# A change to a kernel

A Trainium2 kernel in Tile for eight cores. Each change is traced through the code before it is run; then its result is given, and at the end why.

## The inputs

From the reference program:

~~~python
D_MODEL = 1024
BATCH = 1
SEQ = 512
DEPTH = 1
HEAD_DIM = 64
ATT_Q_HEADS = 8
ATT_KV_HEADS = 2
ATT_GROUP = ATT_Q_HEADS // ATT_KV_HEADS
WINDOW = 128
ROPE_THETA = 10000.0
SGU_HEADS = 8
SGU_CHUNK = 128
ATT_WIDTH = ATT_Q_HEADS * HEAD_DIM
KV_WIDTH = ATT_KV_HEADS * HEAD_DIM
SGU_WIDTH = SGU_HEADS * HEAD_DIM
MIX_WIDTH = ATT_WIDTH + SGU_WIDTH
IN_COLS = ATT_WIDTH + 2 * KV_WIDTH + 2 * SGU_WIDTH
SPLITS = (ATT_WIDTH, ATT_WIDTH + KV_WIDTH, ATT_WIDTH + 2 * KV_WIDTH,
          ATT_WIDTH + 2 * KV_WIDTH + SGU_WIDTH)
PEER_HEADS = 8
PEER_N_KEYS = 128
PEER_N_EXPERTS = PEER_N_KEYS * PEER_N_KEYS
PEER_TOPK = 16
PEER_QDIM = 256
PEER_TOKEN_BLOCK = 128
EPS = 1e-6
kernel_name = "hybrid_sgu_swa_sink_peer_block"
_drawn_inputs = setup_float32
def setup_float32(seed: int = 0) -> dict:
    key = jax.random.key(0)
    ks = jax.random.split(key, 24)
    f32 = jnp.float32
    L, D = DEPTH, D_MODEL
    nrm = lambda k, shape, s: jax.random.normal(k, shape, f32) * s
    gain = lambda k, shape: 1.0 + 0.05 * jax.random.normal(k, shape, f32)
    return {
        "x": jax.random.normal(ks[0], (BATCH, SEQ, D), f32),
        "c": jax.random.normal(ks[1], (BATCH, D), f32),
        "w_ada": nrm(ks[2], (L, D, 6 * D), 0.5 * D ** -0.5),
        "b_ada": nrm(ks[3], (L, 6 * D), 0.02),
        "g_pre_mix": gain(ks[4], (L, D)),
        "g_post_mix": gain(ks[5], (L, D)),
        "g_pre_ffn": gain(ks[6], (L, D)),
        "g_post_ffn": gain(ks[7], (L, D)),
        "w_in": nrm(ks[8], (L, D, IN_COLS), D ** -0.5),
        "w_s": nrm(ks[9], (L, SGU_HEADS, SGU_CHUNK, SGU_CHUNK), SGU_CHUNK ** -0.5),
        "b_s": 1.0 + nrm(ks[10], (L, SGU_HEADS, SGU_CHUNK), 0.02),
        "sgu_ln_g": gain(ks[11], (L, SGU_HEADS, HEAD_DIM)),
        "sgu_ln_b": nrm(ks[12], (L, SGU_HEADS, HEAD_DIM), 0.02),
        "sinks": nrm(ks[13], (L, ATT_Q_HEADS), 0.5),
        "g_att_out": gain(ks[14], (L, ATT_WIDTH)),
        "g_sgu_out": gain(ks[15], (L, SGU_WIDTH)),
        "w_out": nrm(ks[16], (L, MIX_WIDTH, D), MIX_WIDTH ** -0.5),
        "w_query": nrm(ks[17], (L, D, PEER_HEADS * PEER_QDIM), D ** -0.5),
        "sub_keys": nrm(ks[18], (L, PEER_HEADS, 2, PEER_N_KEYS, PEER_QDIM // 2), (PEER_QDIM // 2) ** -0.5),
        "expert_down": nrm(ks[19], (L, PEER_N_EXPERTS, D), D ** -0.5),
        "expert_up": nrm(ks[20], (L, PEER_N_EXPERTS, D), PEER_HEADS ** -0.5),
    }
def setup_float32(seed=0):
    import zlib
    import numpy as np
    out = dict(_drawn_inputs(seed))
    spreads = {}
    factors = {'g_post_ffn': 4.131, 'b_s': 3.058, 'sgu_ln_b': 3.895, 'sinks': 7.413}
    for name, (base, spread) in spreads.items():
        noise = np.random.default_rng([zlib.crc32(name.encode()), seed]).standard_normal(out[name].shape)
        drawn = base * np.exp(spread * noise) if base else spread * noise
        out[name] = __import__('jax').numpy.asarray(drawn.astype(out[name].dtype))
    for name, factor in factors.items():
        out[name] = (out[name] * factor).astype(out[name].dtype)
    return out
def setup_inputs():
    return {k: jnp.asarray(v).astype(jnp.bfloat16) for k, v in setup_float32(0).items()}
~~~

## The kernel

This version passes the check below.

~~~python
import numpy as np
from contextlib import ExitStack
import concourse.bass as bass
from concourse import mybir
from concourse.kernels.custom_comms.mesh import tile_mesh_allgather_device, tile_mesh_alltoall_device
BF = mybir.dt.bfloat16
F32 = mybir.dt.float32
F16 = mybir.dt.float16
U32 = mybir.dt.uint32
ALU = mybir.AluOpType
AF = mybir.ActivationFunctionType
AX = mybir.AxisListType
ET = mybir.EngineType
GRP = [list(range(8))]
EPS = 1e-6
def input_shard_spec():
    e = ("core_a", "core_b", "hbm")
    return {
        "w_ada": (None, e, None),
        "c": (None, e),
        "w_s": (None, e, None, None),
        "b_s": (None, e, None),
        "sgu_ln_g": (None, e, None),
        "sgu_ln_b": (None, e, None),
        "sinks": (None, e),
        "expert_down": (None, e, None),
        "expert_up": (None, e, None),
    }
def _const_f32():
    inv = 10000.0 ** (-np.arange(32, dtype=np.float32) / 32)
    ang = np.arange(512, dtype=np.float32)[:, None] * inv[None, :].astype(np.float32)
    cs = np.stack([np.cos(ang), np.sin(ang)], 1).astype(np.float32)
    return cs.reshape(4, 128, 2, 32).transpose(1, 2, 0, 3).reshape(128, 256)
def _const_bf():
    ident = np.eye(128, dtype=np.float32)
    iota = np.broadcast_to(np.arange(128, dtype=np.float32), (128, 128))
    q = np.arange(128)[:, None]
    k = np.arange(256)[None, :] - 128
    diff = q - k
    valid = (diff >= 0) & (diff < 128)
    m1 = np.where(valid, 0.0, -1e30)
    m0 = np.where(valid & (k >= 0), 0.0, -1e30)
    triu = (np.arange(128)[:, None] <= np.arange(128)[None, :]).astype(np.float32)
    bones = np.zeros((128, 128), np.float32)
    bones[:64, :64] = 1.0 / 512
    bones[64:, 64:] = 1.0 / 512
    ones = np.full((128, 128), 1.0 / 1024, np.float32)
    sel = np.zeros((128, 16), np.float32)
    sel[np.arange(128), np.arange(128) % 16] = 1.0
    return np.concatenate([ident, iota, triu, bones, ones, sel, m0, m1, m1], axis=1)
def kernel(tc, ins, outs):
    with tc.manual_schedule(engines={ET.PE, ET.Activation, ET.DVE, ET.SP}):
        _body(tc, ins, outs)
def _body(tc, ins, outs):
    import ml_dtypes
    nc = tc.nc
    V, S, P, T = nc.vector, nc.scalar, nc.gpsimd, nc.tensor
    SP = nc.sync
    cf_d = nc.inline_tensor(_const_f32(), name="cf_tab")
    cb_d = nc.inline_tensor(_const_bf().astype(ml_dtypes.bfloat16), name="cb_tab")
    e1d = nc.dram_tensor("e1d", [8, 64, 128], F32)
    NM2 = 10
    NW4 = 24
    with ExitStack() as ctx:
        cp = ctx.enter_context(tc.sbuf_pool(name="cp", bufs=1))
        wp = ctx.enter_context(tc.sbuf_pool(name="wp", bufs=1))
        pt = ctx.enter_context(tc.psum_pool(name="pt", bufs=2))
        pb = ctx.enter_context(tc.psum_pool(name="pb", bufs=2))
        mctx = ExitStack()
        pm = mctx.enter_context(tc.psum_pool(name="pm", bufs=1))
        def w4(shape, dt, name):
            return wp.tile(shape, dt, name=name, tag="w4", bufs=NW4)
        def m2(shape, dt, name):
            return wp.tile(shape, dt, name=name, tag="m2", bufs=NM2)
        def m1_(shape, dt, name):
            return wp.tile(shape, dt, name=name, tag="m1", bufs=7)
        def bank(shape, dt=F32, name="bk"):
            return pb.tile(shape, dt, name=name, tag="b")
        def tbank(shape, dt=F32, name="tk"):
            return pt.tile(shape, dt, name=name, tag="t")
        gtile = cp.tile([1, 16], F32, name="gtile")
        gate_n = [0]
        def gate(src):
            j = gate_n[0]
            gate_n[0] += 1
            SP.dma_start(out=gtile[0:1, j:j + 1], in_=src)
        pid = SP.partition_id()
        vpid = V.partition_id()
        NCB = 128 * 5 + 16 + 768
        rows = cp.tile([96, 128], BF, name="rows")
        cb = cp.tile([128, NCB], BF, name="cb")
        cf = cp.tile([128, 256], F32, name="cf")
        wadv = ins["w_ada"][0]
        P.dma_start(out=cb[:, 0:656], in_=cb_d[:, 0:656])
        P.dma_start(out=rows[0:48, :], in_=ins["b_ada"][0].rearrange("(r c) -> r c", c=128))
        cpt = cp.tile([128, 1], BF, name="cpt")
        S.dma_start(out=cpt[:], in_=ins["c"][0].unsqueeze(1))
        wada1 = w4([128, 2048], BF, "wada1")
        S.dma_start(out=wada1[:], in_=wadv[:, 0:2048])
        xall = wp.tile([128, 4, 1024], BF, name="xall", tag="xall", bufs=1)
        for hf in range(2):
            S.dma_start(out=xall[:, 2 * hf:2 * hf + 2], in_=ins["x"][0].rearrange("(b p) d -> p b d", p=128)[:, 2 * hf:2 * hf + 2])
        xt = [xall[:, b] for b in range(4)]
        win = wp.tile([128, 8, 320], BF, name="win")
        wv = ins["w_in"][0].rearrange("(k p) c -> p k c", p=128)
        def ld_win(j, b):
            off = (pid // 4) * 64 + b if j in (1, 2) else pid * 64 + b
            SP.dma_start(out=win[:, :, j * 64:(j + 1) * 64], in_=wv[:, :, bass.ds(off, 64)])
        for i, nm in enumerate(("g_pre_mix", "g_post_mix", "g_pre_ffn", "g_post_ffn")):
            P.dma_start(out=rows[48 + 8 * i:56 + 8 * i, :], in_=ins[nm][0].rearrange("(r c) -> r c", c=128))
        P.dma_start(out=rows[80:88, 0:64], in_=ins["g_att_out"][0].rearrange("(r c) -> r c", c=64))
        P.dma_start(out=rows[80:88, 64:128], in_=ins["g_sgu_out"][0].rearrange("(r c) -> r c", c=64))
        identb = cb[:, 0:128]
        iota = cb[:, 128:256]
        triu = cb[:, 256:384]
        bones = cb[:, 384:512]
        onesb = cb[:, 512:640]
        sel16 = cb[:, 640:656]
        masks = [cb[:, 656:1168], cb[:, 912:1424]]
        epst = cp.tile([128, 1], F32, name="epst")
        mh = cp.tile([128, 4], F32, name="mh")
        dm = cp.tile([128, 2], F32, name="dm")
        V.memset(epst[:], EPS)
        V.memset(mh[:], -0.5)
        V.memset(dm[:, 0:1], 1.0)
        kT = wp.tile([64, 5, 128], F16, name="kT")
        V.memset(kT[:, 0, :], 0.0)
        def preload(func):
            S.activation(dm[:, 1:2], dm[:, 0:1], func)
        wz = cp.tile([128, 512], BF, name="wz")
        V.memset(wz[:], 0.0)
        def warm(n, where=None):
            t = (where or bank)([128, 512], name="warm")
            for _ in range(n):
                T.matmul(t[:], lhsT=wz[:, 0:128], rhs=wz[:], start=True, stop=True)
        ce = cp.tile([128, 1], F32, name="ce")
        ca = cp.tile([128, 1], F32, name="ca")
        cc = cp.tile([128, 2], F16, name="cc")
        preload(AF.Exp)
        S.activation(ce[:], cpt[:], AF.Exp, scale=-1.0)
        preload(AF.Gelu)
        V.tensor_scalar(ce[:], ce[:], 1.0, None, op0=ALU.add)
        V.reciprocal(ce[:], ce[:])
        V.tensor_tensor(out=ca[:], in0=ce[:], in1=cpt[:], op=ALU.mult)
        V.tensor_copy(cc[:, 0:1], ca[:])
        V.tensor_tensor(out=cc[:, 1:2], in0=ca[:], in1=cc[:, 0:1], op=ALU.subtract)
        def ada(w, n, nm):
            pm_ = tbank([128, n, 2], name="pmod" + nm)
            for f in range(n):
                T.matmul(pm_[:, f, :], lhsT=w[f // 16][:, f % 16 * 128:(f % 16 + 1) * 128], rhs=cc[:], start=True, stop=True)
            mine = cp.tile([128, n], F32, name="mymod" + nm)
            V.tensor_reduce(mine[:], pm_[:], axis=AX.X, op=ALU.add)
            allm = cp.tile([128, 8, n], F32, name="modg" + nm)
            tile_mesh_allgather_device(tc, allm[:], mine[:], "R P F -> S P R F", replica_groups=GRP, stream="ada" + nm)
            return allm, mine
        modg1, mine1 = ada([wada1], 16, "1")
        warm(7)
        gate(mine1[0:1, 0:1])
        for j, b in ((0, 0), (1, 512), (2, 640), (3, 768), (4, 1280)):
            ld_win(j, b)
        SP.dma_start(out=cf[:], in_=cf_d[:])
        SP.dma_start(out=cb[:, 656:1424], in_=cb_d[:, 656:1424])
        wsn = cp.tile([128, 128], BF, name="wsn")
        SP.dma_start(out=wsn[:], in_=ins["w_s"][0, 0])
        bs_b = cp.tile([128, 1], BF, name="bs_b")
        SP.dma_start(out=bs_b[:], in_=ins["b_s"][0, 0].unsqueeze(1))
        lng = cp.tile([128, 64], BF, name="lng")
        lnb = cp.tile([128, 64], BF, name="lnb")
        snk_b = cp.tile([128, 1], BF, name="snk_b")
        SP.dma_start(out=lng[:], in_=ins["sgu_ln_g"][0].to_broadcast([128, 64]))
        SP.dma_start(out=lnb[:], in_=ins["sgu_ln_b"][0].to_broadcast([128, 64]))
        SP.dma_start(out=snk_b[:], in_=ins["sinks"][:, :].to_broadcast([128, 1]))
        edv = ins["expert_down"][0].rearrange("(i j) d -> j i d", j=128)
        ed_st = {}
        def ld_ed(i2):
            ed_st[i2] = w4([128, 2, 1024], BF, f"ed{i2}")
            for a in range(2):
                SP.dma_start(out=ed_st[i2][:, a, :], in_=edv[:, 2 * i2 + a, :])
        edT = {}
        fillq = list(range(16))
        def fill(n, eng, where=None):
            for _ in range(n):
                i = fillq.pop(0)
                if i % 2 == 0:
                    edT[i // 2] = w4([128, 2, 8, 128], BF, f"edT{i // 2}")
                p8 = (where or (tbank if i % 2 else bank))([128, 8, 128], BF, name=f"pe{i}")
                for k in range(8):
                    T.transpose(p8[:, k, :], ed_st[i // 2][:, i % 2, k * 128:(k + 1) * 128], identb)
                d = edT[i // 2][:, i % 2]
                if eng == "V":
                    V.tensor_copy(d, p8[:])
                else:
                    S.copy(d, p8[:])
        def xbank(shape, dt=F32, name="xk"):
            return pm.tile(shape, dt, name=name, tag="fx", bufs=2)
        wada2 = []
        for q in range(2):
            t = w4([128, 2048], BF, f"wada2{q}")
            SP.dma_start(out=t[:], in_=wadv[:, 2048 + q * 2048:4096 + q * 2048])
            wada2.append(t)
        ld_ed(0)
        ld_ed(1)
        ld_ed(2)
        ld_ed(3)
        ld_ed(4)
        wo = []
        def ld_wo(h2_):
            t = w4([128, 2, 1024], BF, f"wo{h2_}")
            for a in range(2):
                SP.dma_start(out=t[a * 64:(a + 1) * 64, :, :],
                             in_=ins["w_out"][0][a * 512 + h2_ * 128:a * 512 + h2_ * 128 + 128, :].rearrange("(h p) d -> p h d", p=64))
            wo.append(t)
        ld_wo(0)
        xT = []
        for half in range(2):
            xT.append(w4([128, 4, 512], BF, f"xT{half}"))
        ss = cp.tile([128, 4], F32, name="ss")
        identf = cp.tile([128, 128], F32, name="identf")
        identh = cp.tile([128, 128], F16, name="identh")
        ii = cp.tile([128, 64], F32, name="ii")
        junk = m2([128, 1024], BF, "junk")
        vT = cp.tile([128, 88], F32, name="vT")
        def rowsT():
            ps = tbank([128, 88], BF, name="pv")
            T.transpose(ps[:], rows[0:88, :], identb[0:88, 0:88])
            V.tensor_copy(vT[:], ps[:])
        def xblock(b):
            S.activation(junk[:], xt[b], AF.Square, accum_out=ss[:, b:b + 1])
            p8 = tbank([128, 8, 128], BF, name=f"px{b}")
            for k in range(8):
                T.transpose(p8[:, k, :], xt[b][:, k * 128:(k + 1) * 128], identb)
            for hf in range(2):
                (S.copy if b == 3 else V.tensor_copy)(xT[hf][:, :, b * 128:(b + 1) * 128], p8[:, hf * 4:hf * 4 + 4, :])
        xblock(0)
        xblock(1)
        rowsT()
        warm(3)
        gpm, gqm, gpf, gqf, gout = (vT[:, 48 + 8 * i:56 + 8 * i] for i in range(5))
        mod1 = cp.tile([128, 16], F32, name="mod1")
        V.tensor_reduce(mod1[:], modg1[:].rearrange("p r f -> p f r"), axis=AX.X, op=ALU.add)
        V.tensor_tensor(out=mod1[:], in0=mod1[:], in1=vT[:, 0:16], op=ALU.add)
        sh1, sc1 = mod1[:, 0:8], mod1[:, 8:16]
        a1 = cp.tile([128, 8], F32, name="a1")
        V.scalar_tensor_tensor(a1[:], sc1, 1.0, gpm, op0=ALU.add, op1=ALU.mult)
        shh = cp.tile([128, 8, 2], F16, name="shh")
        V.tensor_copy(shh[:], sh1.unsqueeze(2).to_broadcast([128, 8, 2]))
        xblock(2)
        xblock(3)
        msq = cp.tile([128, 4], F32, name="msq")
        r = cp.tile([128, 4], F32, name="r")
        V.tensor_scalar(msq[:], ss[:], 1.0 / 1024, EPS, op0=ALU.mult, op1=ALU.add)
        P.tensor_tensor(out=r[:], in0=msq[:], in1=mh[:], op=ALU.pow)
        ctr = cp.tile([128, 4, 32], F32, name="ctr")
        strr = cp.tile([128, 4, 32], F32, name="strr")
        P.tensor_tensor(out=ctr[:], in0=cf[:, 0:128].rearrange("p (b f) -> p b f", b=4), in1=r[:].unsqueeze(2).to_broadcast([128, 4, 32]), op=ALU.mult)
        P.tensor_tensor(out=strr[:], in0=cf[:, 128:256].rearrange("p (b f) -> p b f", b=4), in1=r[:].unsqueeze(2).to_broadcast([128, 4, 32]), op=ALU.mult)
        wd = wp.tile([128, 8, 320], F16, name="wd")
        for k in range(8):
            if k in (2, 5):
                S.activation(wd[:, k, :], win[:, k, :], AF.Copy, scale=a1[:, k:k + 1])
            else:
                V.tensor_scalar(wd[:, k, :], win[:, k, :], a1[:, k:k + 1], None, op0=ALU.mult)
        rin = cp.tile([128, 4], F32, name="rin")
        rin2 = cp.tile([128, 4, 2], F16, name="rin2")
        V.tensor_tensor(out=rin[:], in0=msq[:], in1=r[:], op=ALU.mult)
        V.tensor_copy(identh[:], identb)
        V.tensor_copy(rin2[:, :, 0], rin[:])
        V.tensor_tensor(out=rin2[:, :, 1], in0=rin[:], in1=rin2[:, :, 0], op=ALU.subtract)
        V.tensor_copy(identf[:], identb)
        V.tensor_tensor(out=ii[:], in0=identb[:, 0:64], in1=identb[:, 64:128], op=ALU.add)
        bs = cp.tile([128, 1], F32, name="bs")
        V.tensor_copy(bs[:], bs_b[:])
        ppq = xbank([128, 4, 128], name="ppq")
        ppv = pm.tile([128, 2, 512], F32, name="ppv")
        def pv_(b):
            return ppv[:, b // 2, b % 2 * 192:b % 2 * 192 + 192]
        warm(2)
        pbias = bank([2, 320], name="pbias")
        for k in range(8):
            T.matmul(pbias[:], lhsT=shh[:, k, :], rhs=win[:, k, :], start=(k == 0), stop=(k == 7))
        bias2 = cp.tile([2, 320], F16, name="bias2")
        S.copy(bias2[:], pbias[:])
        prr = bank([2, 4, 128], F16, name="prr")
        rrow = cp.tile([2, 4, 128], F16, name="rrow")
        for k in range(8):
            for b in range(4):
                T.matmul(ppq[:, b, :], lhsT=xT[k // 4][:, k % 4, b * 128:(b + 1) * 128], rhs=wd[:, k, 0:128], start=(k == 0 and b == 0), stop=False)
            if k == 5:
                for b in range(4):
                    T.transpose(prr[:, b, :], rin2[:, b, :], identh[:])
                V.tensor_copy(rrow[:], prr[:])
        for b in range(4):
            T.matmul(ppq[:, b, :], lhsT=rrow[:, b, :], rhs=bias2[:, 0:128], start=False, stop=(b == 3))
        p1 = xbank([128, 128], BF, name="pws")
        T.transpose(p1[:], wsn[:], identb)
        psc = []
        for pr in range(2):
            t = bank([128, 2, 256], name=f"psc{pr}")
            psc.append(t)
            T.matmul(t[:].rearrange("p a k -> p (a k)"), lhsT=identb, rhs=masks[pr], start=True, stop=False)
        t1 = m2([128, 4, 4, 32], F32, "t1")
        t2 = m2([128, 4, 4, 32], F32, "t2")
        qk16 = m1_([128, 4, 128], F16, "qk16")
        def cw_(t, n):
            return t[:].unsqueeze(2).to_broadcast([128, 4, n, 32])
        pq4 = ppq[:].rearrange("p b (g f) -> p b g f", f=32)
        t1a = t1[:].rearrange("p b (h a) f -> p b h a f", h=2)
        t2a = t2[:].rearrange("p b (h a) f -> p b h a f", h=2)
        qka = qk16[:].rearrange("p b (h a f) -> p b h a f", h=2, a=2)
        V.tensor_tensor(out=t1[:], in0=pq4, in1=cw_(ctr, 4), op=ALU.mult)
        V.tensor_tensor(out=t2[:], in0=pq4, in1=cw_(strr, 4), op=ALU.mult)
        V.tensor_tensor(out=qka[:, :, :, 0, :], in0=t1a[:, :, :, 0, :], in1=t2a[:, :, :, 1, :], op=ALU.subtract)
        V.tensor_tensor(out=qka[:, :, :, 1, :], in0=t1a[:, :, :, 1, :], in1=t2a[:, :, :, 0, :], op=ALU.add)
        uv = m2([128, 4, 128], F32, "uv")
        v16 = m1_([128, 4, 64], F16, "v16")
        for k in range(5):
            for b in range(4):
                T.matmul(pv_(b), lhsT=xT[k // 4][:, k % 4, b * 128:(b + 1) * 128], rhs=wd[:, k, 128:320], start=(k == 0 and b % 2 == 0), stop=False)
        pqk = [tbank([64, 4, 128], F16, name=f"pqk{a}") for a in range(2)]
        for a in range(2):
            for b in range(4):
                T.transpose(pqk[a][:, b, :], qk16[:, b, a * 64:(a + 1) * 64], identh[:])
        qT = m1_([64, 4, 128], F16, "qT")
        S.activation(qT[:], pqk[0][:], AF.Copy, scale=0.125)
        V.tensor_copy(kT[:, 1:5, :], pqk[1][:])
        wsT = cp.tile([128, 128], BF, name="wsT")
        V.tensor_tensor(out=wsT[:], in0=p1[:], in1=triu, op=ALU.mult)
        for k in range(5, 8):
            for b in range(4):
                T.matmul(pv_(b), lhsT=xT[k // 4][:, k % 4, b * 128:(b + 1) * 128], rhs=wd[:, k, 128:320], start=(k == 0 and b % 2 == 0), stop=False)
        for b in range(4):
            T.matmul(pv_(b), lhsT=rrow[:, b, :], rhs=bias2[:, 128:320], start=False, stop=(b % 2 == 1))
        for b in range(4):
            S.activation(uv[:, b, :], pv_(b)[:, 64:192], AF.Gelu, scale=r[:, b:b + 1])
        preload(AF.Exp)
        snk = cp.tile([128, 1], F32, name="snk")
        V.tensor_copy(snk[:], snk_b[:])
        p16 = m2([128, 4, 256], F16, "p16")
        den = cp.tile([128, 4], F32, name="den")
        negm = cp.tile([128, 4], F32, name="negm")
        mx = cp.tile([128, 4], F32, name="mx")
        for pr in range(2):
            for a in range(2):
                b = pr * 2 + a
                T.matmul(psc[pr][:, a, :], lhsT=qT[:, b, :], rhs=kT[:, b:b + 2, :].rearrange("p a b -> p (a b)"), start=False, stop=(a == 1))
        for pr in range(2):
            if pr:
                mv = cp.tile([128, 4, 2], F32, name="mv")
                bst = cp.tile([128, 4, 6], F32, name="bst")
                for b in range(4):
                    V.bn_stats(bst[:, b, :], uv[:, b, 64:128])
                for b in range(4):
                    V.bn_aggr(mv[:, b, :], bst[:, b, :])
                rs = cp.tile([128, 4], F32, name="rs")
                V.tensor_scalar(rs[:], mv[:, :, 1], EPS, None, op0=ALU.add)
                P.tensor_tensor(out=rs[:], in0=rs[:], in1=mh[:], op=ALU.pow)
                modg2, mine2 = ada(wada2, 32, "2")
                gate(mine2[0:1, 0:1])
                for h2_ in range(1, 4):
                    ld_wo(h2_)
            V.tensor_reduce(mx[:, 2 * pr:2 * pr + 2], psc[pr][:], axis=AX.X, op=ALU.max)
            V.tensor_scalar(negm[:, 2 * pr:2 * pr + 2], mx[:, 2 * pr:2 * pr + 2], snk[:], -1.0, op0=ALU.max, op1=ALU.mult)
            for a in range(2):
                b = pr * 2 + a
                S.activation(p16[:, b, :], psc[pr][:, a, :], AF.Exp, bias=negm[:, b:b + 1], accum_out=den[:, b:b + 1])
        sk_e = cp.tile([128, 4], F32, name="sk_e")
        S.activation(sk_e[:], negm[:], AF.Exp, bias=snk[:])
        for b in range(4):
            S.activation(v16[:, b, :], pv_(b)[:, 0:64], AF.Copy, scale=r[:, b:b + 1])
        fill(2, "S", xbank)
        vn = m1_([128, 4, 64], F32, "vn")
        vn16 = m1_([128, 4, 64], F16, "vn16")
        for b in range(4):
            V.tensor_scalar(vn[:, b, :], uv[:, b, 64:128], mv[:, b, 0:1], rs[:, b:b + 1], op0=ALU.subtract, op1=ALU.mult)
        V.tensor_tensor(out=vn[:], in0=vn[:], in1=lng[:].unsqueeze(1).to_broadcast([128, 4, 64]), op=ALU.mult)
        V.tensor_tensor(out=vn16[:], in0=vn[:], in1=lnb[:].unsqueeze(1).to_broadcast([128, 4, 64]), op=ALU.add)
        rden = cp.tile([128, 4], F32, name="rden")
        ppt = [bank([128, 4, 128], F16, name=f"ppt{a}") for a in range(2)]
        for b in range(4):
            for a in range(2):
                if b == 0 and a == 0:
                    continue
                T.transpose(ppt[b // 2][:, b % 2 * 2 + a, :], p16[:, b, a * 128:(a + 1) * 128], identh[:])
        pT = m2([128, 8, 128], F16, "pT")
        V.tensor_copy(pT[:, 1:4, :], ppt[0][:, 1:4, :])
        V.tensor_copy(pT[:, 4:8, :], ppt[1][:])
        V.tensor_tensor(out=rden[:], in0=den[:], in1=sk_e[:], op=ALU.add)
        V.reciprocal(rden[:], rden[:])
        pmx = tbank([128, 4, 64], name="pmx")
        T.matmul(pmx[:].rearrange("p a b -> p (a b)"), lhsT=wsT[:], rhs=vn16[:].rearrange("p a b -> p (a b)"), start=True, stop=True)
        patt = bank([128, 4, 64], name="patt")
        for b in range(4):
            T.matmul(patt[:, b, :], lhsT=pT[:, 2 * b + 1, :], rhs=v16[:, b, :], start=True, stop=(b == 0))
            if b:
                T.matmul(patt[:, b, :], lhsT=pT[:, 2 * b, :], rhs=v16[:, b - 1, :], start=False, stop=True)
        as_ = m2([128, 4, 128], F32, "as_")
        V.scalar_tensor_tensor(as_[:, :, 64:128], pmx[:], bs[:], uv[:, :, 0:64], op0=ALU.add, op1=ALU.mult)
        V.tensor_tensor(out=as_[:, :, 0:64], in0=patt[:], in1=rden[:].unsqueeze(2).to_broadcast([128, 4, 64]), op=ALU.mult)
        pas = bank([128, 4, 128], name="pas")
        for b in range(4):
            T.transpose(pas[:, b, :], as_[:, b, :], identf[:])
        ysend = m2([128, 8, 64], F32, "ysend")
        S.copy(ysend[:].rearrange("p s (b t) -> p s b t", b=4), pas[:].rearrange("p b (s t) -> p s b t", s=8))
        preload(AF.Sqrt)
        yT = m2([128, 8, 64], F32, "yT")
        tile_mesh_alltoall_device(tc, yT[:], ysend[:], replica_groups=GRP, stream="mix")
        mctx.close()
        pc = ctx.enter_context(tc.psum_pool(name="pc", bufs=4))
        def cbank(shape, dt=F32, name="bk"):
            return pc.tile(shape, dt, name=name, tag="c")
        gate(ysend[0:1, 0, 0:1])
        wq = []
        wqv = ins["w_query"][0].rearrange("(k p) c -> p k c", p=128)
        def ld_wq(k):
            t = w4([128, 2048], BF, f"wq{k}")
            for a in range(2):
                SP.dma_start(out=t[:, a * 1024:(a + 1) * 1024], in_=wqv[:, k, a * 1024:(a + 1) * 1024])
            wq.append(t)
        for i in range(5, 8):
            ld_ed(i)
        sk = w4([128, 16, 128], BF, "sk")
        SP.dma_start(out=sk[:], in_=ins["sub_keys"][0].rearrange("h p n d -> (h p n) d").rearrange("(q r) d -> q r d", r=16))
        for k in range(8):
            ld_wq(k)
        def bc(v, w=64):
            return v.unsqueeze(2).to_broadcast([128, 8, w])
        def norm_sq(src, name, w=64):
            sq = wp.tile([128, 8, w], BF, name="sq" + name, tag="sq", bufs=2)
            S.activation(sq[:], src, AF.Square)
            return sq
        def norm_sum(sq, ones_l, name, w=64):
            pss = tbank([128, w], name="pss" + name)
            for k in range(8):
                T.matmul(pss[:], lhsT=ones_l, rhs=sq[:, k, :], start=(k == 0), stop=(k == 7))
            rt = cp.tile([128, w], F32, name="rt" + name)
            S.activation(rt[:], pss[:], AF.Sqrt, bias=epst[:])
            V.reciprocal(rt[:], rt[:])
            return rt[:].unsqueeze(1).to_broadcast([128, 8, w])
        fill(1, "S")
        fill(2, "V")
        warm(4, cbank)
        sq = norm_sq(yT[:], "y")
        yg = m2([128, 8, 64], F32, "yg")
        V.tensor_tensor(out=yg[:], in0=yT[:], in1=bc(gout), op=ALU.mult)
        rr = norm_sum(sq, bones, "y")
        yh = m1_([128, 8, 64], F16, "yh")
        V.tensor_tensor(out=yh[:], in0=yg[:], in1=rr, op=ALU.mult)
        mod2 = cp.tile([128, 32], F32, name="mod2")
        V.tensor_reduce(mod2[:], modg2[:].rearrange("p r f -> p f r"), axis=AX.X, op=ALU.add)
        V.tensor_tensor(out=mod2[:], in0=mod2[:], in1=vT[:, 16:48], op=ALU.add)
        gt1, sh2, sc2, gt2 = (mod2[:, 8 * i:8 * i + 8] for i in range(4))
        a2 = cp.tile([128, 8], F32, name="a2")
        V.scalar_tensor_tensor(a2[:], sc2, 1.0, gpf, op0=ALU.add, op1=ALU.mult)
        gg1 = cp.tile([128, 8], F32, name="gg1")
        V.tensor_tensor(out=gg1[:], in0=gt1, in1=gqm, op=ALU.mult)
        gg2 = cp.tile([128, 8], F32, name="gg2")
        V.tensor_tensor(out=gg2[:], in0=gt2, in1=gqf, op=ALU.mult)
        xoT = cp.tile([128, 8, 64], F32, name="xoT")
        for half in range(2):
            V.tensor_copy(xoT[:, half * 4:half * 4 + 4, :].rearrange("p k (b t) -> p k b t", b=4),
                          xT[half][:].rearrange("p k (b q) -> p k b q", b=4)[:, :, :, bass.ds(vpid * 16, 16)])
        fill(3, "S")
        pw = []
        sq = wp.tile([128, 8, 64], BF, name="sqw", tag="sq", bufs=2)
        y1 = m2([128, 8, 64], F32, "y1")
        for g in range(2):
            pw.append(cbank([128, 4, 64], name=f"pw{g}"))
            for d4 in range(4):
                dc = g * 4 + d4
                for h in range(8):
                    T.matmul(pw[g][:, d4, :], lhsT=wo[h // 2][:, h % 2, dc * 128:(dc + 1) * 128], rhs=yh[:, h, :], start=(h == 0), stop=(h == 7))
            S.activation(sq[:, g * 4:g * 4 + 4], pw[g][:], AF.Square)
        for g in range(2):
            V.tensor_tensor(out=y1[:, g * 4:g * 4 + 4], in0=pw[g][:], in1=gg1[:, g * 4:g * 4 + 4].unsqueeze(2).to_broadcast([128, 4, 64]), op=ALU.mult)
        rr = norm_sum(sq, onesb, "w")
        fill(2, "S")
        warm(5, cbank)
        V.tensor_tensor(out=y1[:], in0=y1[:], in1=rr, op=ALU.mult)
        x1 = m2([128, 8, 64], F32, "x1")
        V.tensor_tensor(out=x1[:], in0=y1[:], in1=xoT[:], op=ALU.add)
        sq = norm_sq(x1[:], "x")
        h2 = m2([128, 8, 64], F32, "h2")
        V.tensor_tensor(out=h2[:], in0=x1[:], in1=bc(a2[:]), op=ALU.mult)
        rr = norm_sum(sq, onesb, "x")
        fill(2, "S")
        warm(3, cbank)
        V.tensor_tensor(out=h2[:], in0=h2[:], in1=rr, op=ALU.mult)
        h2h = m1_([128, 8, 64], F16, "h2h")
        h2l = m1_([128, 8, 64], F16, "h2l")
        V.tensor_tensor(out=h2h[:], in0=h2[:], in1=bc(sh2), op=ALU.add)
        h2a = wp.tile([128, 8, 512], F16, name="h2a", tag="xall", bufs=1)
        tile_mesh_allgather_device(tc, h2a[:], h2h[:].rearrange("p a b -> p (a b)"), "R P F -> S P R F", replica_groups=GRP, stream="h2")
        V.tensor_tensor(out=h2[:], in0=h2[:], in1=bc(sh2), op=ALU.add)
        V.tensor_tensor(out=h2l[:], in0=h2[:], in1=h2h[:], op=ALU.subtract)
        preload(AF.Gelu)
        gate(h2h[0:1, 0, 0:2].bitcast(F32))
        pq = [bank([128, 8, 64], name=f"pq{g}") for g in range(2)]
        def qk_(k, part):
            for hp in range(16):
                T.matmul(pq[hp // 8][:, hp % 8, :], lhsT=wq[k][:, hp * 128:(hp + 1) * 128], rhs=part[:, k, :],
                         start=(k == 0 and part is h2h and hp % 8 == 0), stop=(k == 7 and part is h2l and hp % 8 == 7))
        AT = wp.tile([128, 16, 512], BF, name="AT")
        def expA(i):
            pa = cbank([128, 512], name=f"pa{i}")
            for k in range(8):
                T.matmul(pa[:].rearrange("p (r t) -> p r t", r=8), lhsT=edT[i // 2][:, i % 2, k, :], rhs=h2a[:, :, k * 64:(k + 1) * 64], start=(k == 0), stop=(k == 7))
            S.activation(AT[:, i, :], pa[:], AF.Gelu)
        for k2 in range(0, 8, 2):
            for part in (h2h, h2l):
                qk_(k2, part)
                qk_(k2 + 1, part)
        skT = wp.tile([128, 16, 128], BF, name="skT")
        for g in range(2):
            p8 = tbank([128, 8, 128], BF, name=f"psk{g}")
            for k in range(8):
                T.transpose(p8[:, k, :], sk[:, g * 8 + k, :], identb)
            S.copy(skT[:].rearrange("p h (a r) -> p r (h a)", r=16)[:, g * 8:(g + 1) * 8, :], p8[:])
        expA(0)
        qh = m2([128, 16, 64], F16, "qh")
        ql = m2([128, 16, 64], F16, "ql")
        sS = wp.tile([128, 4, 2, 128], F32, name="sS")
        for g in range(2):
            V.tensor_copy(qh[:, g * 8:(g + 1) * 8, :], pq[g][:])
            V.tensor_tensor(out=ql[:, g * 8:(g + 1) * 8, :], in0=pq[g][:], in1=qh[:, g * 8:(g + 1) * 8, :], op=ALU.subtract)
        expA(1)
        for g in range(2):
            pS = tbank([128, 2, 2, 128], name=f"pS{g}")
            for tl in range(2):
                for hh in range(2):
                    h = 2 * (2 * g + tl) + hh
                    for p in range(2):
                        T.matmul(pS[hh * 64:(hh + 1) * 64, tl, p, :], lhsT=qh[:, 2 * h + p, :], rhs=skT[:, 2 * h + p, :], start=True, stop=False)
                        T.matmul(pS[hh * 64:(hh + 1) * 64, tl, p, :], lhsT=ql[:, 2 * h + p, :], rhs=skT[:, 2 * h + p, :], start=False, stop=True)
            V.tensor_copy(sS[:, 2 * g:2 * g + 2], pS[:])
        eu = []
        euv = ins["expert_up"][0].rearrange("(i j) d -> j i d", j=128)
        def ld_eu(i2):
            t = w4([128, 2, 1024], BF, f"eu{i2}")
            SP.dma_start(out=t[:], in_=euv[:, 2 * i2:2 * i2 + 2, :])
            eu.append(t)
        m0 = cp.tile([128, 4, 16], F32, name="m0")
        m1 = cp.tile([128, 4, 16], F32, name="m1")
        ix = cp.tile([128, 4, 16], U32, name="ix")
        nm1 = cp.tile([128, 4], F32, name="nm1")
        s2 = m2([128, 4, 128], F32, "s2")
        e1s = m2([128, 4, 128], F32, "e1s")
        for tl in range(4):
            V.max(m1[:, tl, 0:8], sS[:, tl, 1, :])
        V.tensor_scalar(nm1[:], m1[:, :, 0], -1.0, None, op0=ALU.mult)
        for tl in range(4):
            S.activation(e1s[:, tl, :], sS[:, tl, 1, :], AF.Exp, bias=nm1[:, tl:tl + 1])
        ld_eu(0)
        ld_eu(1)
        for hh in range(2):
            SP.dma_start(out=e1d[hh * 4:hh * 4 + 4].rearrange("l t n -> t l n"), in_=e1s[hh * 64:hh * 64 + 64])
        e1b = {}
        def ld_e1b(c):
            for u in range(2):
                e1b[c, u] = wp.tile([128, 8, 128], F32, name=f"e1b{c}{u}", tag="e1b", bufs=4)
                SP.dma_start(out=e1b[c, u][:], in_=e1d[:, c * 16 + u * 8:c * 16 + u * 8 + 8, :].rearrange("a t n -> a (t n)").unsqueeze(1).to_broadcast([8, 16, 1024]))
        ld_e1b(0)
        ld_e1b(1)
        for i2 in range(2, 8):
            ld_eu(i2)
        for tl in range(4):
            V.match_replace(s2[:, tl, :], m1[:, tl, 0:8], sS[:, tl, 1, :], -1e30)
            V.max(m1[:, tl, 8:16], s2[:, tl, :])
        for i in range(2, 7):
            expA(i)
        for tl in range(4):
            V.max(m0[:, tl, 0:8], sS[:, tl, 0, :])
        for tl in range(4):
            V.match_replace(s2[:, tl, :], m0[:, tl, 0:8], sS[:, tl, 0, :], -1e30)
        for tl in range(4):
            V.max(m0[:, tl, 8:16], s2[:, tl, :])
        for tl in range(4):
            V.max_index(ix[:, tl, 0:8], m0[:, tl, 0:8], sS[:, tl, 0, :])
        for tl in range(4):
            V.max_index(ix[:, tl, 8:16], m0[:, tl, 8:16], s2[:, tl, :])
        m0s = cp.tile([128, 4, 16], F32, name="m0s")
        m1s = cp.tile([128, 4, 16], F32, name="m1s")
        V.tensor_tensor(out=m0s[:], in0=m0[:], in1=m0[:, :, 0:1].to_broadcast([128, 4, 16]), op=ALU.subtract)
        V.tensor_tensor(out=m1s[:], in0=m1[:], in1=m1[:, :, 0:1].to_broadcast([128, 4, 16]), op=ALU.subtract)
        cand = cp.tile([128, 4, 54], F32, name="cand")
        off = 0
        for a, b, n in ((0, 1, 16), (1, 2, 8), (2, 4, 5), (4, 8, 3), (8, 16, 1)):
            sz = (b - a) * n
            V.tensor_tensor(out=cand[:, :, off:off + sz].rearrange("p t (a n) -> p t a n", n=n),
                            in0=m0s[:, :, a:b].unsqueeze(3).to_broadcast([128, 4, b - a, n]),
                            in1=m1s[:, :, 0:n].unsqueeze(2).to_broadcast([128, 4, b - a, n]), op=ALU.add)
            off += sz
        ctop = cp.tile([128, 4, 24], F32, name="ctop")
        cw = cp.tile([128, 4, 54], F32, name="cw")
        for tl in range(4):
            V.max(ctop[:, tl, 0:8], cand[:, tl, :])
        for tl in range(4):
            V.match_replace(cw[:, tl, :], ctop[:, tl, 0:8], cand[:, tl, :], -1e30)
        for tl in range(4):
            V.max(ctop[:, tl, 8:16], cw[:, tl, :])
        for tl in range(4):
            V.match_replace(cw[:, tl, :], ctop[:, tl, 8:16], cw[:, tl, :], -1e30)
        for tl in range(4):
            V.max(ctop[:, tl, 16:24], cw[:, tl, :])
        q3 = cp.tile([128, 3, 4, 16], F32, name="q3")
        pre = cp.tile([128, 3, 4, 16], F32, name="pre")
        mid = cp.tile([128, 4], F32, name="mid")
        V.tensor_tensor(out=mid[:], in0=ctop[:, :, 15], in1=ctop[:, :, 16], op=ALU.add)
        V.tensor_copy(pre[:, 1], ctop[:, :, 0:16])
        V.scalar_tensor_tensor(pre[:, 0], mid[:].unsqueeze(2).to_broadcast([128, 4, 16]), 0.5, m0s[:], op0=ALU.mult, op1=ALU.subtract)
        V.tensor_copy(pre[:, 2], m0s[:])
        V.scalar_tensor_tensor(pre[:, 0], m1s[:, :, 15:16].to_broadcast([128, 4, 16]), 1.0 + 1e-5, pre[:, 0], op0=ALU.mult, op1=ALU.max)
        V.tensor_copy(q3[:, 2], ix[:])
        ex = cp.tile([128, 3, 4, 16], F32, name="ex")
        S.activation(ex[:], pre[:], AF.Exp)
        preload(AF.Gelu)
        zz = cp.tile([128, 4], F32, name="zz")
        V.tensor_reduce(zz[:], ex[:, 1], axis=AX.X, op=ALU.add)
        V.tensor_copy(q3[:, 0], ex[:, 0])
        V.reciprocal(zz[:], zz[:])
        V.tensor_tensor(out=q3[:, 1], in0=ex[:, 2], in1=zz[:].unsqueeze(2).to_broadcast([128, 4, 16]), op=ALU.mult)
        for i in range(7, 9):
            expA(i)
        ptk = tbank([128, 3, 64], name="ptk")
        for a in range(3):
            for hh in range(2):
                q = slice(hh * 64, hh * 64 + 64)
                T.matmul(ptk[q, a, :], lhsT=q3[q, a].rearrange("p t k -> p (t k)"), rhs=ii[q, :], start=True, stop=True)
        tk = cp.tile([128, 3, 64], F32, name="tkT")
        V.tensor_copy(tk[:], ptk[:])
        fill(len(fillq), "S")
        Rt, oht, grt = {}, {}, {}
        def gate_ops(c):
            Rt[c] = w4([128, 16, 128], BF, f"R{c}")
            oht[c] = w4([128, 16, 128], BF, f"oh{c}")
            for t in range(16):
                tt = c * 16 + t
                V.scalar_tensor_tensor(Rt[c][:, t, :], e1b[c, t // 8][:, t % 8, :], tk[:, 0, tt:tt + 1], e1b[c, t // 8][:, t % 8, :], op0=ALU.is_ge, op1=ALU.mult)
                (P if t % 2 else V).tensor_scalar(oht[c][:, t, :], iota, tk[:, 2, tt:tt + 1], tk[:, 1, tt:tt + 1], op0=ALU.is_equal, op1=ALU.mult)
        gst = {}
        def gate_mm(c, q4):
            if q4 == 0:
                gst[c] = w4([128, 8, 16, 16], BF, f"gs{c}")
            gs = gst[c]
            pg = bank([128, 4, 128], name=f"pg{c}{q4}")
            for t in range(4):
                T.matmul(pg[:, t, :], lhsT=Rt[c][:, q4 * 4 + t, :], rhs=oht[c][:, q4 * 4 + t, :], start=True, stop=True)
            S.copy(gs[:].rearrange("p s i t -> p (s i) t")[:, :, q4 * 4:q4 * 4 + 4], pg[:].rearrange("p t i -> p i t"))
            if q4 == 3:
                grt[c] = w4([128, 8, 16, 16], BF, f"gr{c}")
                tile_mesh_alltoall_device(tc, grt[c][:].rearrange("p s i t -> p s (i t)"), gs[:].rearrange("p s i t -> p s (i t)"), replica_groups=GRP, stream=f"g{c % 2}")
        gat, yrt, y2t, obt, rrt, sqt, pzt, oat = {}, {}, {}, {}, {}, {}, {}, {}
        def ga_op(c):
            gat[c] = w4([128, 16, 8, 16], BF, f"ga{c}")
            for u in range(2 if c == 0 else 1):
                v = slice(u * 8, u * 8 + 8) if c == 0 else slice(0, 16)
                V.tensor_tensor(out=gat[c][:, v], in0=grt[c][:].rearrange("p r i t -> p i r t")[:, v],
                                in1=AT[:].rearrange("p i (r t) -> p i r t", r=8)[:, v, :, c * 16:(c + 1) * 16], op=ALU.mult)
        def experts(c, hooks):
            py = [cbank([128, 512], name=f"py{c}{hf}") for hf in range(2)]
            yb = m2([128, 1024], BF, f"yb{c}")
            yrt[c] = m2([128, 1024], BF, f"yr{c}")
            def mm_(i, hf):
                T.matmul(py[hf][:], lhsT=gat[c][:, i].rearrange("p r t -> p (r t)"), rhs=eu[i // 2][:, i % 2, hf * 512:(hf + 1) * 512],
                         start=(i == 0), stop=(i == 15))
            if c < 3:
                for i in range(16):
                    mm_(i, 0)
                    mm_(i, 1)
                    if i in hooks:
                        hooks[i]()
                S.copy(yb[:, 0:512], py[0][:])
                S.copy(yb[:, 512:1024], py[1][:])
                tile_mesh_alltoall_device(tc, yrt[c][:], yb[:], "R (S t) d -> S (R t) d", replica_groups=GRP, stream=f"y{c % 2}")
            else:
                for n in range(32):
                    mm_(n % 16, n // 16)
                    if n % 16 == 15:
                        h_ = slice(n // 16 * 512, n // 16 * 512 + 512)
                        S.copy(yb[:, h_], py[n // 16][:])
                        tile_mesh_alltoall_device(tc, yrt[c][:, h_], yb[:, h_], "R (S t) d -> S (R t) d", replica_groups=GRP, stream=f"y{1 - n // 16}")
                    if n % 2 and n // 2 in hooks:
                        hooks[n // 2]()
        def fin1(c):
            pz = tbank([128, 8, 16], name=f"pz{c}")
            pzt[c] = pz
            for dc in range(8):
                T.matmul(pz[:, dc, :], lhsT=yrt[c][:, dc * 128:(dc + 1) * 128], rhs=sel16, start=True, stop=True)
            sqt[c] = norm_sq(pz[:], f"f{c}", 16)
            y2t[c] = wp.tile([128, 8, 16], F32, name=f"y2{c}", tag="y2", bufs=2)
            V.tensor_tensor(out=y2t[c][:], in0=pz[:], in1=bc(gg2[:], 16), op=ALU.mult)
        def fin2(c):
            rr = norm_sum(sqt[c], onesb, f"f{c}", 16)
            V.tensor_tensor(out=y2t[c][:], in0=y2t[c][:], in1=rr, op=ALU.mult)
            ob = wp.tile([128, 2, 16, 4], BF, name=f"ob{c}", tag="ob", bufs=2)
            V.tensor_tensor(out=ob[:].rearrange("p u t k -> p k u t"), in0=y2t[c][:].rearrange("p (k u) t -> p k u t", u=2),
                            in1=x1[:, :, c * 16:(c + 1) * 16].rearrange("p (k u) t -> p k u t", u=2), op=ALU.add)
            obt[c] = ob
        def fin3(c):
            po = tbank([64, 2, 128], BF, name=f"po{c}")
            for u in range(2):
                T.transpose(po[:, u, :], obt[c][:, u].rearrange("p t k -> p (t k)"), identb)
            obr = wp.tile([64, 2, 128], BF, name=f"obr{c}", tag="sq", bufs=2)
            V.tensor_copy(obr[:], po[:])
            oat[c] = w4([64, 8, 256], BF, f"oa{c}")
            tile_mesh_allgather_device(tc, oat[c][:], obr[:].rearrange("p u e -> p (u e)"), "R P F -> S P R F", replica_groups=GRP, stream=f"o{c % 2}")
            SP.dma_start(out=outs[0][0, c * 128:(c + 1) * 128, :].rearrange("(r t) (k e) -> (t k) r e", r=8, e=256), in_=oat[c][:])
        def mm(c):
            return {2 * q + 1: (lambda q=q: gate_mm(c, q)) for q in range(4)}
        def fins(**k):
            return {int(i[1:]): (lambda f=f: f[0](f[1])) for i, f in k.items()}
        gate_ops(0)
        for i in range(9, 13):
            expA(i)
        for q in range(4):
            gate_mm(0, q)
        gate_ops(1)
        ld_e1b(2)
        for i in range(13, 16):
            expA(i)
        ga_op(0)
        gate_ops(2)
        ld_e1b(3)
        experts(0, {**mm(1), **{9 + 2 * q: (lambda q=q: gate_mm(2, q)) for q in range(4)}})
        preload(AF.Sqrt)
        ga_op(1)
        gate_ops(3)
        experts(1, {**fins(i8=(fin1, 0), i10=(fin2, 0), i13=(fin3, 0))})
        ga_op(2)
        experts(2, {**mm(3), **fins(i8=(fin1, 1), i10=(fin2, 1), i13=(fin3, 1))})
        ga_op(3)
        experts(3, fins(i8=(fin1, 2), i10=(fin2, 2), i13=(fin3, 2)))
        fin1(3)
        fin2(3)
        fin3(3)
~~~

## The check

Each version is built for the chip and then run in the instruction-level simulator with its race detector on. The run must end, and the outputs must be finite and agree with the reference within bounds. A version can fail by a data race, a semaphore race, a deadlock, NaN or inf, wrong values, a read of memory that it has not written, or a refusal by the build. The simulator fills memory that was never written with NaN and refuses most reads of bytes that still belong to an earlier tile. Tile gives a tile its slot at its first write; tiles of one tag take their slots in the order in which the code first writes them, while other ready work may be reordered; a deadlock over slots is found when the kernel is built.

## Change 1, to the kernel above

~~~diff
--- before.py
+++ after.py
@@ -416,12 +416,16 @@
             for a in range(2):
                 SP.dma_start(out=t[:, a * 1024:(a + 1) * 1024], in_=wqv[:, k, a * 1024:(a + 1) * 1024])
             wq.append(t)
-        for i in range(5, 8):
-            ld_ed(i)
+        ld_ed(5)
+        for k in range(8):
+            ld_wq(k)
         sk = w4([128, 16, 128], BF, "sk")
         SP.dma_start(out=sk[:], in_=ins["sub_keys"][0].rearrange("h p n d -> (h p n) d").rearrange("(q r) d -> q r d", r=16))
-        for k in range(8):
-            ld_wq(k)
+        ld_ed(6)
+        ld_ed(7)
+        def vp(out, in0, in1, op):
+            for E, k in ((V, slice(0, 6)), (P, slice(6, 8))):
+                E.tensor_tensor(out=out[:, k], in0=in0[:, k], in1=in1[:, k], op=op)
         def bc(v, w=64):
             return v.unsqueeze(2).to_broadcast([128, 8, w])
         def norm_sq(src, name, w=64):
@@ -441,10 +445,10 @@
         warm(4, cbank)
         sq = norm_sq(yT[:], "y")
         yg = m2([128, 8, 64], F32, "yg")
-        V.tensor_tensor(out=yg[:], in0=yT[:], in1=bc(gout), op=ALU.mult)
+        vp(yg, yT, bc(gout), ALU.mult)
         rr = norm_sum(sq, bones, "y")
         yh = m1_([128, 8, 64], F16, "yh")
-        V.tensor_tensor(out=yh[:], in0=yg[:], in1=rr, op=ALU.mult)
+        vp(yh, yg, rr, ALU.mult)
         mod2 = cp.tile([128, 32], F32, name="mod2")
         V.tensor_reduce(mod2[:], modg2[:].rearrange("p r f -> p f r"), axis=AX.X, op=ALU.add)
         V.tensor_tensor(out=mod2[:], in0=mod2[:], in1=vT[:, 16:48], op=ALU.add)
@@ -475,19 +479,19 @@
         rr = norm_sum(sq, onesb, "w")
         fill(2, "S")
         warm(5, cbank)
-        V.tensor_tensor(out=y1[:], in0=y1[:], in1=rr, op=ALU.mult)
+        vp(y1, y1, rr, ALU.mult)
         x1 = m2([128, 8, 64], F32, "x1")
-        V.tensor_tensor(out=x1[:], in0=y1[:], in1=xoT[:], op=ALU.add)
+        vp(x1, y1, xoT, ALU.add)
         sq = norm_sq(x1[:], "x")
         h2 = m2([128, 8, 64], F32, "h2")
-        V.tensor_tensor(out=h2[:], in0=x1[:], in1=bc(a2[:]), op=ALU.mult)
+        vp(h2, x1, bc(a2[:]), ALU.mult)
         rr = norm_sum(sq, onesb, "x")
         fill(2, "S")
         warm(3, cbank)
-        V.tensor_tensor(out=h2[:], in0=h2[:], in1=rr, op=ALU.mult)
+        vp(h2, h2, rr, ALU.mult)
         h2h = m1_([128, 8, 64], F16, "h2h")
         h2l = m1_([128, 8, 64], F16, "h2l")
-        V.tensor_tensor(out=h2h[:], in0=h2[:], in1=bc(sh2), op=ALU.add)
+        vp(h2h, h2, bc(sh2), ALU.add)
         h2a = wp.tile([128, 8, 512], F16, name="h2a", tag="xall", bufs=1)
         tile_mesh_allgather_device(tc, h2a[:], h2h[:].rearrange("p a b -> p (a b)"), "R P F -> S P R F", replica_groups=GRP, stream="h2")
         V.tensor_tensor(out=h2[:], in0=h2[:], in1=bc(sh2), op=ALU.add)
@@ -509,13 +513,13 @@
             for part in (h2h, h2l):
                 qk_(k2, part)
                 qk_(k2 + 1, part)
+        expA(0)
         skT = wp.tile([128, 16, 128], BF, name="skT")
         for g in range(2):
             p8 = tbank([128, 8, 128], BF, name=f"psk{g}")
             for k in range(8):
                 T.transpose(p8[:, k, :], sk[:, g * 8 + k, :], identb)
             S.copy(skT[:].rearrange("p h (a r) -> p r (h a)", r=16)[:, g * 8:(g + 1) * 8, :], p8[:])
-        expA(0)
         qh = m2([128, 16, 64], F16, "qh")
         ql = m2([128, 16, 64], F16, "ql")
         sS = wp.tile([128, 4, 2, 128], F32, name="sS")
@@ -695,24 +699,58 @@
             V.tensor_tensor(out=ob[:].rearrange("p u t k -> p k u t"), in0=y2t[c][:].rearrange("p (k u) t -> p k u t", u=2),
                             in1=x1[:, :, c * 16:(c + 1) * 16].rearrange("p (k u) t -> p k u t", u=2), op=ALU.add)
             obt[c] = ob
+        def send(c, obr):
+            oat[c] = w4([64, 8, 256], BF, f"oa{c}")
+            tile_mesh_allgather_device(tc, oat[c][:], obr[:].rearrange("p u e -> p (u e)"), "R P F -> S P R F", replica_groups=GRP, stream=f"o{c % 2}")
+            SP.dma_start(out=outs[0][0, c * 128:(c + 1) * 128, :].rearrange("(r t) (k e) -> (t k) r e", r=8, e=256), in_=oat[c][:])
         def fin3(c):
             po = tbank([64, 2, 128], BF, name=f"po{c}")
             for u in range(2):
                 T.transpose(po[:, u, :], obt[c][:, u].rearrange("p t k -> p (t k)"), identb)
             obr = wp.tile([64, 2, 128], BF, name=f"obr{c}", tag="sq", bufs=2)
             V.tensor_copy(obr[:], po[:])
-            oat[c] = w4([64, 8, 256], BF, f"oa{c}")
-            tile_mesh_allgather_device(tc, oat[c][:], obr[:].rearrange("p u e -> p (u e)"), "R P F -> S P R F", replica_groups=GRP, stream=f"o{c % 2}")
-            SP.dma_start(out=outs[0][0, c * 128:(c + 1) * 128, :].rearrange("(r t) (k e) -> (t k) r e", r=8, e=256), in_=oat[c][:])
+            send(c, obr)
+        x1r = []
+        def x1rows():
+            t = m1_([128, 2, 16, 4], F32, "x1p")
+            P.tensor_copy(t[:].rearrange("p u t k -> p k u t"), x1[:, :, 48:64].rearrange("p (k u) t -> p k u t", u=2))
+            px = tbank([64, 2, 128], name="px1")
+            for u in range(2):
+                T.transpose(px[:, u, :], t[:, u].rearrange("p t k -> p (t k)"), identf[:])
+            x1r.append(m1_([64, 2, 128], F32, "x1r"))
+            S.copy(x1r[0][:], px[:])
+        def fin_last():
+            pz = tbank([128, 8, 16], name="pz3")
+            for dc in range(8):
+                T.matmul(pz[:, dc, :], lhsT=yrt[3][:, dc * 128:(dc + 1) * 128], rhs=sel16, start=True, stop=True)
+            sq = norm_sq(pz[:], "f3", 16)
+            u_ = wp.tile([128, 2, 16, 4], F32, name="y23", tag="y2", bufs=2)
+            V.tensor_tensor(out=u_[:].rearrange("p u t k -> p k u t"), in0=pz[:].rearrange("p (k u) t -> p k u t", u=2),
+                            in1=gg2[:].rearrange("p (k u) -> p k u", u=2).unsqueeze(3).to_broadcast([128, 4, 2, 16]), op=ALU.mult)
+            pss = tbank([64, 1], name="pssf3")
+            for k in range(8):
+                T.matmul(pss[:], lhsT=sq[:, k, :].unsqueeze(2).to_broadcast([128, 16, 4]), rhs=onesb[:, 0:1], start=(k == 0), stop=(k == 7))
+            pu = cbank([64, 2, 128], name="pu")
+            for u in range(2):
+                T.transpose(pu[:, u, :], u_[:, u].rearrange("p t k -> p (t k)"), identf[:])
+            rt = cp.tile([64, 1], F32, name="rtf3")
+            S.activation(rt[:], pss[:], AF.Sqrt, bias=epst[0:64])
+            V.reciprocal(rt[:], rt[:])
+            obr = wp.tile([64, 2, 128], BF, name="obr3", tag="sq", bufs=2)
+            V.scalar_tensor_tensor(obr[:], pu[:], rt[:, 0:1], x1r[0][:], op0=ALU.mult, op1=ALU.add)
+            send(3, obr)
         def mm(c):
             return {2 * q + 1: (lambda q=q: gate_mm(c, q)) for q in range(4)}
         def fins(**k):
             return {int(i[1:]): (lambda f=f: f[0](f[1])) for i, f in k.items()}
         gate_ops(0)
-        for i in range(9, 13):
+        for i in range(9, 12):
             expA(i)
-        for q in range(4):
-            gate_mm(0, q)
+        gate_mm(0, 0)
+        gate_mm(0, 1)
+        expA(12)
+        gate_mm(0, 2)
+        gate_mm(0, 3)
         gate_ops(1)
         ld_e1b(2)
         for i in range(13, 16):
@@ -724,11 +762,9 @@
         preload(AF.Sqrt)
         ga_op(1)
         gate_ops(3)
-        experts(1, {**fins(i8=(fin1, 0), i10=(fin2, 0), i13=(fin3, 0))})
         ga_op(2)
-        experts(2, {**mm(3), **fins(i8=(fin1, 1), i10=(fin2, 1), i13=(fin3, 1))})
-        ga_op(3)
+        experts(1, {8: lambda: fin1(0), 9: lambda: gate_mm(3, 0), 10: lambda: fin2(0), 11: lambda: gate_mm(3, 1),
+                    12: lambda: gate_mm(3, 2), 13: lambda: fin3(0), 14: lambda: gate_mm(3, 3)})
+        experts(2, {2: lambda: ga_op(3), 4: lambda: x1rows(), 8: lambda: fin1(1), 10: lambda: fin2(1), 13: lambda: fin3(1)})
         experts(3, fins(i8=(fin1, 2), i10=(fin2, 2), i13=(fin3, 2)))
-        fin1(3)
-        fin2(3)
-        fin3(3)
+        fin_last()
~~~

### Trace

1. The diff, in order.
- Loads: `ed5`, `wq0..7`, `sk`, `ed6`, `ed7` replace `ed5..7`, `sk`, `wq0..7` (tag `w4`, 24 slots, SP queue).
- `vp` splits seven `tensor_tensor` calls over VectorE (k 0..5) and GpSimd (k 6, 7): `yg`, `yh`, `y1`, `x1`, `h2` twice, `h2h`.
- `expA(0)` moves ahead of the `skT` transposes (tags `c`, `t`).
- `send` is split from `fin3`. New `x1rows` uses tags `m1` and `t`. New `fin_last` uses `t`, `c`, `y2`, `sq` and a `cp` tile `rtf3`.
- `expA(12)` moves between the `gate_mm(0, ·)` calls.
- `ga_op(2)` goes before `experts(1)`, `gate_mm(3, ·)` into `experts(1)`, and `ga_op(3)` and `x1rows` into `experts(2)`. `fin_last` replaces the last three calls.

2. Tag `w4`, loads. First writes in code order: `wada1` (1), `wada2` (2, 3), `ed0..4` (4–8), `wo0` (9), `xT` (10, 11), `wo1..3` (12–14), `edT0` (15), `ed5` (16), `wq0..7` (17–24), `sk` (25), `ed6`, `ed7` (26, 27). Does 25 wait on something later? The dead tiles by then are `wada1`, read only by the first `ada`, both `wada2`, read by the second `ada` earlier in the code, and `ed0`, read by fills 0 and 1. Three slots suffice. `edT1` (28) takes `ed0`'s. `edT2` is first written at fill 4, after fills 2 and 3 finished with `ed1`; `edT3..5` follow likewise.

3. Do fills find their data? The fills before the query matmuls number 2+1+2+3+2+2 = 12, so i = 0..11 use `ed0..5`. Fills 12..15 come in `fill(len(fillq), "S")` after `ptk` and read `ed6` and `ed7`, long loaded. By then the `wq`, `wo` and `xT` slots are released, so `eu0..7`, `edT6` and `edT7` have room.

4. `vp`, operands. GpSimd may not touch PSUM. `yT`, `yg`, `y1`, `x1`, `h2` and `xoT` are SBUF; `rr` is a view of `rt` in `cp`; `bc(gout)`, `bc(a2[:])` and `bc(sh2)` view `vT`, `a2` and `mod2`, also SBUF. None is a PSUM tile. Shapes are [128,6,64] and [128,2,64], with slices on dim 1 of a broadcast [128,8,64].

5. `vp`, ordering. Does any reader miss the GpSimd part? `yh[:, h, :]` for h = 6, 7 is read by the `pw` matmuls; `norm_sq(x1[:])` and the gather of `h2h[:]` read whole tiles. Tile tracks tile accesses and emits the semaphores, so each waits for both writers. The later `V.tensor_tensor(out=h2[:], in0=h2[:], in1=bc(sh2)...)` overwrites `h2[:, 6:8]`, which GpSimd reads for `h2h`; that write-after-read is tracked as well. The Trainium skill's GPSIMD page says that consecutive Pool instructions do not order different cores, but here each core re-reads only its own 16 partitions. Every in-place call stays inside its own k slice.

6. `expA(0)` earlier: it needs `edT0` (fills 0 and 1) and `h2a`, whose gather hangs on `h2h` and on nothing later on the PE. `pa0` keeps its place in tag `c`, since `psk` uses `t`. Nothing circular. `expA(12)` reads `edT6`, written by the fills before `gate_ops(0)`.

7. Reordered experts. `grt[2]` is created by `gate_mm(2, 3)` at hook 15 of `experts(0)` and `ga_op(2)` comes after it: the name exists. VectorE then blocks on that exchange, which needs ScalarE's `gs2` copies, themselves fed by `Rt[2]` and `oht[2]`, earlier. `Rt[3]` and `oht[3]` precede `ga_op(2)` too, so `gate_mm(3, 0..3)` at hooks 9, 11, 12, 14 is fed. `grt[3]` appears at hook 14 of `experts(1)`; `ga_op(3)` runs at hook 2 of `experts(2)`, before `experts(3)` reads `gat[3]`. No cycle.

8. Live `w4` tiles at the end of `experts(1)`: `eu` 8, `ga1`, `ga2`, `gs3`, `gr3`, `R3`, `oh3`, `oa0`, plus at most `gs2`, `gr2`, `gs1`, `gr1`: 19 of 24. `ga3` makes 20. The streams keep their sequence: `g1` carries c = 1 then 3, `o0` carries 0 then 2. The inside of `tile_mesh_alltoall_device` is left out.

9. `x1rows`. `x1p` is 2·16·4·4 = 512 B and `x1r` is 1024 B; `qk16` already sets the `m1` slot to 1024 B, so there is no growth. Of the eight older `m1` tiles all are dead by then. The GpSimd copy is SBUF to SBUF, each side [128,4,2,16]; `t[p,u,t,k] = x1[p, 2k+u, 48+t]`, the layout of `ob` for c = 3. The fp32 transposes with `identf` write [64,128] pieces of `px`, 1024 B in one bank.

10. `fin_last`, values. `u_[p,u,t,k] = pz[p,2k+u,t]·gg2[p,2k+u]`; `gg2` reshaped (k u) matches. `pu` holds it transposed, rows 4t+k. `pss` row 4t+k sums `sq[:, dc, t]` over partitions and dc with weight 1/1024 from `onesb[:, 0:1]`: the mean square that `norm_sum` gave, now one per row. `obr = pu·rt + x1r` equals the older `y2·rr + x1`, in `po`'s layout. `send(3, obr)` writes rows 384..511.

11. `fin_last`, legality. The last op has one PSUM tensor input (`pu`); `rt` and `x1r` are SBUF. `pz` and `pss` fill the two `t` slots after `po2` is copied. `pu` takes a `c` slot where four exist and only `py3` uses two. The six `pc`-free banks are unaffected: 2+2+4 = 8 in total. `epst[0:64]` has 64 partitions like `pss`.

12. Is `lhsT=sq[:, k, :].unsqueeze(2).to_broadcast([128, 16, 4])` a legal stationary operand? It is [128,16,4], 64 columns with a zero inner step, and dim 0 still supplies the partitions. The SBUF page of the Trainium skill describes an operand as a start address with `step_elem`/`num_elem` pairs, 4-D, which holds this. M = 64 equals `pss`'s partitions. Earlier stationary operands are all flattened to two dims, so a builder check on rank remains unseen; the printed lines show three-dim moving operands accepted.

13. Correction to step 11: "six `pc`-free banks" is a miscount; `pt` and `pb` have four banks and `pc` four, eight in all. The allocation stands.

14. Forecast. No printed line yields a race, cycle or wrong value. The riskiest new access is the broadcast stationary operand of `pss`; its 64 columns match the `[64, 1]` output, and the operand form has room for the zero step. A pass is expected, with a build refusal as the remainder.

Verdict before the run: it passes the check (chance of passing: 82 in 100).

### Result

The version was refused by the build.

~~~text
AssertionError: matmul: the stationary operand (lhsT) lowers to [[128, 128], [1, 16], [0, 4]], which must be a [K, M] pattern with exactly one free dimension (got 3 dims including the partition dim); slice or rearrange lhsT so its free dims merge (the compiler back end: "RHS AP can only have one free dimension")
~~~

## Trying a fix

The build refuses a matmul whose stationary operand lowers to [[128, 128], [1, 16], [0, 4]]. Those numbers are `lhsT=sq[:, k, :].unsqueeze(2).to_broadcast([128, 16, 4])` in `fin_last`: row step 128 (8·16) over 128 partitions, 16 tokens at step 1, 4 copies at step 0. A step of 1 and a step of 0 cannot merge, so two free dims remain where one is allowed. Step 12 checked columns and rank of the general operand form, and left this limit open. A repair that keeps `sq` as the stationary operand must supply 64 columns with one step, in the order 4t+k of `pu` and `x1r`. Writing the squares four times each into a [128, 8, 64] tile does that; repeating on the output side instead would need partitions copied. All other stationary operands printed are two-dimensional slices or flattened contiguous tiles.

~~~diff
--- before.py
+++ after.py
@@ -724,5 +724,6 @@
             for dc in range(8):
                 T.matmul(pz[:, dc, :], lhsT=yrt[3][:, dc * 128:(dc + 1) * 128], rhs=sel16, start=True, stop=True)
-            sq = norm_sq(pz[:], "f3", 16)
+            sq = wp.tile([128, 8, 64], BF, name="sqf3", tag="sq", bufs=2)
+            S.activation(sq[:].rearrange("p k (t r) -> p k t r", r=4), pz[:].unsqueeze(3).to_broadcast([128, 8, 16, 4]), AF.Square)
             u_ = wp.tile([128, 2, 16, 4], F32, name="y23", tag="y2", bufs=2)
             V.tensor_tensor(out=u_[:].rearrange("p u t k -> p k u t"), in0=pz[:].rearrange("p (k u) t -> p k u t", u=2),
@@ -730,5 +731,5 @@
             pss = tbank([64, 1], name="pssf3")
             for k in range(8):
-                T.matmul(pss[:], lhsT=sq[:, k, :].unsqueeze(2).to_broadcast([128, 16, 4]), rhs=onesb[:, 0:1], start=(k == 0), stop=(k == 7))
+                T.matmul(pss[:], lhsT=sq[:, k, :], rhs=onesb[:, 0:1], start=(k == 0), stop=(k == 7))
             pu = cbank([64, 2, 128], name="pu")
             for u in range(2):
~~~

`sq[:, k, :]` is now [128, 64] with one free step, and its column 4t+r holds the square of token t, so `pss` keeps its rows. The tile takes 1024 B, as `sqw` already does in tag `sq`, and the order of that tag is unchanged. The new risk is the zero-step PSUM source of the ScalarE call. A larger one is that nothing after the refused matmul, nor the schedule and races of the whole change, has been tested yet. Chance of passing: 82 in 100.

The patched version passed the check.

The run confirms that a stationary operand of 64 real columns is accepted and that the rest of the change passes the check; the patched version was not run on a chip. The patch cures the fault and gives up no part of the change; `Square` now writes 512 elements per partition instead of 128. A separate copy of a [128, 8, 16] `sq` into the repeated tile would give the same values; it was not run.

## Why change 1 failed

The rule comes from the message: lhsT must be a [K, M] pattern with exactly one free dimension, after free dims that can merge have been merged. By the arithmetic of the steps, two free dims of more than one element each merge only if the outer step equals the inner step times the inner count; here 1 is not 0 · 4. Before the change the last chunk went through `norm_sum`, where `ones_l` was the stationary operand and `sq[:, k, :]` the moving one, so nothing had to be repeated into 64 columns.

On a chip. The build refuses this version, so no program exists and nothing reaches a chip.

The trace in hindsight. Step 12 went wrong. It found that "The SBUF page of the Trainium skill describes an operand as a start address with `step_elem`/`num_elem` pairs, 4-D, which holds this." That is the general encoding; it was taken as leave for lhsT. The step noted that earlier stationary operands are flattened, left a builder check on rank open, and set beside it that moving operands may have three dims, which says nothing about lhsT. Step 14 repeats the error when it says that the operand form has room for the zero step.

The printed code points the other way: `q3[q, a].rearrange("p t k -> p (t k)")` and `gat[c][:, i].rearrange("p r t -> p (r t)")` merge before use as lhsT, while a moving operand such as `h2a[:, :, k * 64:(k + 1) * 64]` goes in with three dims. That habit is a hint; the rule itself is in the message.

Step 11's "six" was withdrawn in step 13.

To carry over. When a change hands a broadcast or strided view to a matmul as lhsT, write out its [step, count] pairs and check that the free dims merge into one; a zero-step dim inside a step-1 dim does not, even where a moving operand of several dims is accepted.
